# A change to a kernel

A Trainium2 kernel in raw Bass. Each change is traced through the code before it is run; then its result is given, and at the end why.

## The inputs

From the reference program:

~~~python
D_MODEL = 1024
BATCH = 1
SEQ = 256
DEPTH = 2
PLE_DIM = 256
NORM_EPS = 1e-6
N_EVEN = (DEPTH + 1) // 2
N_ODD = DEPTH // 2
CHUNK = 64
MIX_WIDTH = D_MODEL
GLA_HEADS = 4
GLA_DV = MIX_WIDTH // (2 * GLA_HEADS)
GLA_DK = GLA_DV // 2
GLA_GATE_RANK = 16
GLA_GATE_NORM = 16.0
RET_HEADS = 4
RET_DV = MIX_WIDTH // (2 * RET_HEADS)
RET_DK = RET_DV // 2
ROPE_BASE = 10000.0
EVEN_SPLIT_SIZES = (GLA_HEADS * GLA_DK, GLA_HEADS * GLA_DK, GLA_HEADS * GLA_DV, GLA_HEADS * GLA_DV, GLA_GATE_RANK, RET_HEADS * RET_DK, RET_HEADS * RET_DK, RET_HEADS * RET_DV, RET_HEADS * RET_DV)
EVEN_PROJ = sum(EVEN_SPLIT_SIZES)
POOL_WINDOWS = (2, 4, 8, 16)
POOL_GROUPS = 4
POOL_WIDTH = MIX_WIDTH // 2
POOL_GROUP_WIDTH = POOL_WIDTH // POOL_GROUPS
S5_H = 16
S5_P = 64
S5_WIDTH = MIX_WIDTH - POOL_WIDTH
S5_GROUPS = S5_WIDTH // S5_H
DT_MIN = 1e-3
DT_MAX = 1e-1
PEER_HEADS = 8
PEER_NKEYS = 128
PEER_EXPERTS = PEER_NKEYS * PEER_NKEYS
PEER_TOPK = 16
PEER_DKEY = 256
PEER_BLOCK = 128
~~~

The reference program's inputs, by name, type and shape:

~~~text
x: float32 [1, 256, 1024]
p: float32 [2, 1, 256, 256]
positions: int32 [256]
norm_mix_w: float32 [2, 1024]
norm_ffn_w: float32 [2, 1024]
norm_ple_w: float32 [2, 1024]
final_norm_w: float32 [1024]
ev_w_in: float32 [1, 1024, 3088]
ev_gla_w_up: float32 [1, 16, 256]
ev_gla_b_up: float32 [1, 256]
ev_gla_norm_w: float32 [1, 128]
ev_ret_norm_w: float32 [1, 512]
ev_w_out: float32 [1, 1024, 1024]
od_w_in: float32 [1, 1024, 1024]
od_pool_w: float32 [1, 4, 128, 128]
od_pool_scale: float32 [1, 512]
od_s5_a_re: float32 [1, 32, 64]
od_s5_a_im: float32 [1, 32, 64]
od_s5_log_dt: float32 [1, 32]
od_s5_b_re: float32 [1, 32, 64, 16]
od_s5_b_im: float32 [1, 32, 64, 16]
od_s5_c_re: float32 [1, 32, 16, 64]
od_s5_c_im: float32 [1, 32, 16, 64]
od_s5_d: float32 [1, 32, 16]
od_s5_w_glu: float32 [1, 512, 512]
od_s5_b_glu: float32 [1, 512]
od_w_out: float32 [1, 1024, 1024]
peer_w_q: float32 [2, 1024, 2048]
peer_sub_keys: float32 [2, 8, 2, 128, 128]
peer_u: float32 [2, 16384, 1024]
peer_v: float32 [2, 16384, 1024]
ple_w_proj: float32 [2, 256, 1024]
ple_w_gate: float32 [2, 1024, 1024]
~~~

## The kernel

This version passes the check below. Parts that the changes do not touch are left out, as marked.

~~~python
from contextlib import ExitStack
import numpy as np
import concourse.bass as bass
from concourse import mybir
ALU = mybir.AluOpType
ACT = mybir.ActivationFunctionType
F32 = mybir.dt.float32
F32R = mybir.dt.float32r
I32 = mybir.dt.int32
U32 = mybir.dt.uint32
AX_X = mybir.AxisListType.X
P = 128
SEQ = 256
NB = SEQ // P
D = 1024
DC = D // P
DEPTH = 2
EPS = 1e-6
CHUNK = 64
HEADS = 8
HD = 64
PAIRS = HEADS // 2
GATE_RANK = 16
GATE_NORM = 16.0
NKEYS = 128
TOPK = 16
PH = 8
HP = 2 * PH
PLE = 256
S5_TILES = 16
AHEAD = 36
NG = SEQ // 4
WINDOWS = (2, 4, 8, 16)
TWO_PI = 2.0 * np.pi
ROUND = 1.5 * 2.0 ** 23
# ... lines 36 to 38 left out
PI_LOW = 3.1415925
LOWEST = -3.4e38
OUTPUTS = []
def plan_outputs():
    def add(taker, *names):
        OUTPUTS.extend((n, taker) for n in names)
    def transposed(site):
        add("dve", *[f"xnT{site}.{i}" for i in range(4)])
    def peer(layer):
        add("act", *[f"q{layer}.{i}" for i in range(8)])
        add("act", *[f"scores{layer}.{i}" for i in range(8)])
        add("act", *[f"routes{layer}.{i}" for i in range(2)])
    def ple(layer):
        add("act", *[f"gate{layer}.{i}" for i in range(4)])
        add("dve", *[f"ple{layer}.{i}" for i in range(4)])
# ... lines 54 to 71 left out
    for half in range(2):
# ... lines 73 to 81 left out
NUMBER = {name: n for n, (name, _) in enumerate(OUTPUTS)}
RANK = {name: sum(t == taker for _, t in OUTPUTS[:n]) for n, (name, taker) in enumerate(OUTPUTS)}
CONST = {}
def constants():
# ... lines 86 to 89 left out
    scale = HD ** -0.5
# ... lines 91 to 99 left out
    parts = [
        ("ident", np.eye(P)), ("iota", np.tile(p, (P, 1))), ("iota16", np.tile(p[:16], (P, 1))),
        ("gend", gend), ("kdec", kdec), ("freq", np.tile(freq, (P, 1))),
        ("retmask", retmask.reshape(P, -1)), ("qdec", qdec.reshape(P, -1)), ("starts", np.tile(starts, (P, 1))),
        ("time", np.tile(t, (P, 1))),
# ... lines 105 to 109 left out
    count = np.stack([1.0 / np.minimum(t + 1.0, w) for w in WINDOWS])
    return (np.concatenate([a for _, a in parts], axis=1).astype(np.float32),
            np.tile(count.reshape(1, -1), (P, 1)).astype(np.float32))
NCONST = constants()[0].shape[1]
COL = {}
# ... lines 115 to 118 left out
NCOL = sum(w for _, w in COL.values())
SITES = ("mix0", "ffn0", "ple0", "mix1", "ffn1", "ple1")
def program(nc, consts, counts, cols, rows, pos, x, pT, w_even, w_ra, w_up, w_out0, w_odd, w_pool, s5_b, s5_c,
            w_glu, w_out1, w_q, keys, u_tab, v_tab, w_ple, w_gate, out):
    with ExitStack() as ctx:
        def sb(name, shape, dt=F32):
            return ctx.enter_context(nc.sbuf_tensor(name, shape, dt))
        def sem(name):
            return ctx.enter_context(nc.semaphore(name))
        banks = [ctx.enter_context(nc.psum_tensor(f"bank{i}", [P, 512], F32)) for i in range(8)]
        big = sb("big", [P, 32768])
        raw = sb("raw", [P, 4096])
# ... lines 131 to 136 left out
        routesT = sb("routesT", [P, 3, SEQ])
        small = sb("small", [P, 600])
        def C(name):
            a, b = CONST[name]
            return cst[:, a:b]
        def K(name, i=0, n=None):
            a, w = COL[name]
            return col[:, a + i:a + (i + n if n else w)]
        def region(base, a, n):
            return base[:, a:a + n]
# ... lines 147 to 159 left out
        s_odd = sem("w_odd_loaded")
        s_s5 = sem("s5_loaded")
        s_late = sem("glu_pool_loaded")
        s_u = [sem(f"u_loaded{i}") for i in range(2)]
        s_v = [sem(f"v_loaded{i}") for i in range(2)]
        s_out = sem("out_stored")
        pe_out = sem("pe_output")
        taken = {"act": sem("act_took"), "dve": sem("dve_took")}
# ... lines 168 to 190 left out
        s_best = sem("best_minus_max")
        s_exp = sem("best_exp")
        s_route = sem("routes_ready")
        s_ab = sem("onehot_ready")
        s_wps = sem("w_psum_ready")
        s_wsb = sem("w_ready")
        s_wmul = sem("w_times_hidden")
        s_xh = sem("x_high_ready")
        s_xl = sem("x_low_ready")
        s_uh = sem("u_high_ready")
        s_ul = sem("u_low_ready")
        s_uused = sem("u_halves_used")
        s_vh = sem("v_high_ready")
        s_vl = sem("v_low_ready")
        s_vused = sem("v_halves_used")
# ... lines 206 to 220 left out
        count = {}
        def done(eng, ins, s):
            count[s] = count.get(s, 0) + 1
            ins.then_inc(s, 1)
            eng.wait_ge(s, count[s])
        def took(eng, ins, who):
            done(eng, ins, taken[who])
        def output(pe, name):
            n = NUMBER[name]
            if n >= 8:
                before, taker = OUTPUTS[n - 8]
                pe.wait_ge(taken[taker], RANK[before] + 1)
            return banks[n % 8]
        def arrive(eng, name):
            eng.wait_ge(pe_out, NUMBER[name] + 1)
            return banks[NUMBER[name] % 8]
        def ready(eng, name):
            eng.wait_ge(taken[dict(OUTPUTS)[name]], RANK[name] + 1)
        wring = [region(big, 4096 * i, 4096).rearrange("p (c n) -> p c n", c=DC) for i in range(3)]
        at = [12288]
        def place(n):
            a = at[0]
            at[0] += n
            assert at[0] <= 32768, at[0]
            return region(big, a, n)
# ... lines 246 to 248 left out
        QT = place(1024).rearrange("p (q t) -> p q t", q=PAIRS)
        KT = place(1024).rearrange("p (q t) -> p q t", q=PAIRS)
        QI = place(1024).rearrange("p (q t) -> p q t", q=PAIRS)
        KI = place(1024).rearrange("p (b f) -> p b f", b=NB)
        Vf = place(2048)
        V = Vf.rearrange("p (b f) -> p b f", b=NB)
        MT = Vf.rearrange("p (c t) -> p c t", c=DC)
        SGf = place(2048)
        SG = SGf.rearrange("p (b f) -> p b f", b=NB)
        qrf = place(2048)
        QKB = qrf[:, 0:1024].rearrange("p (b f) -> p b f", b=NB)
        ROT = qrf[:, 1024:2048].rearrange("p (b f) -> p b f", b=NB)
        SQ = qrf
        ST = place(1024).rearrange("p (b h i) -> p b h i", b=NB, h=HEADS)
        STATE = place(1536).rearrange("p (n q e) -> p n q e", n=3, q=PAIRS)
        Of = place(2048)
        O = Of.rearrange("p (b f) -> p b f", b=NB)
# ... lines 266 to 275 left out
        SGL = region(big, 2560, 1024).rearrange("p (c t) -> p c t", c=4)
        PM = region(big, 3584, 1024).rearrange("p (c t) -> p c t", c=4)
        P1 = region(big, 4608, 1024).rearrange("p (c t) -> p c t", c=4)
        P2 = region(big, 5632, 1024).rearrange("p (c t) -> p c t", c=4)
        INV = region(big, 6656, 1024).rearrange("p (c t) -> p c t", c=4)
        cosE = region(big, 8192, 2048).rearrange("p (j t) -> p j t", j=8)
        sinE = region(big, 10240, 2048).rearrange("p (j t) -> p j t", j=8)
        VS = region(big, 12288, 4096)
        YS = region(big, 16384, 4096)
        WS = region(big, 20480, 4096)
# ... lines 286 to 288 left out
        UC = region(big, 27648, 1024).rearrange("p (c t) -> p c t", c=4)
        UD = region(big, 28672, 1024).rearrange("p (c t) -> p c t", c=4)
        MT1 = region(big, 29696, 2048).rearrange("p (c t) -> p c t", c=DC)
        Z = region(big, 31744, 1024).rearrange("p (c t) -> p c t", c=4)
        YD = SGL
        wq = region(big, 0, 16384).rearrange("p (c n) -> p c n", c=DC)
        qT = region(big, 16384, 4096).rearrange("p (g t) -> p g t", g=HP)
        SC = region(big, 20480, 4096).rearrange("p (b g k) -> p b g k", b=NB, g=HP)
        keysT = region(big, 24576, 2048).rearrange("p (g k) -> p g k", g=HP)
        CAND = region(big, 26624, 2048).rearrange("p (h c) -> p h c", h=PH)
        EQ = region(big, 28672, 2048)
        tk = [region(big, 30720 + 256 * i, 256) for i in range(8)]
        W = big[:, :].rearrange("p (b t) -> p b t", t=SEQ)
        OH = xnT[:, :, :].rearrange("p c t -> p (c t)").rearrange("p (b w t k) -> p b w t k", b=2, w=2, t=4)
        PF = [xnT[:, i, :] for i in range(2)]
        xh = halves[:, 0:2048].rearrange("p (c t) -> p c t", c=DC)
        xl = halves[:, 2048:4096].rearrange("p (c t) -> p c t", c=DC)
        uh, ul, vh, vl = [[halves[:, 4096 + 1024 * k + 512 * i:4608 + 1024 * k + 512 * i] for i in range(2)]
                          for k in range(4)]
        ph, pl = [[halves[:, 8192 + 512 * k + 256 * i:8448 + 512 * k + 256 * i] for i in range(2)] for k in range(2)]
        halves_of = [(uh, ul), (vh, vl)]
        uraw = [raw[:, 1024 * i:1024 * i + 1024] for i in range(2)]
        vraw = [raw[:, 2048 + 1024 * i:3072 + 1024 * i] for i in range(2)]
        wgate = region(big, 0, 8192).rearrange("p (c n) -> p c n", c=DC)
        wple = region(big, 8192, 2048).rearrange("p (c n) -> p c n", c=2)
        pTs = region(big, 10240, 512).rearrange("p (c t) -> p c t", c=2)
        GT = region(big, 12288, 2048).rearrange("p (b f) -> p b f", b=NB)
        def sm(i, n):
            return small[:, i:i + n]
        def over_b(eng, body, start, stop):
            pairs = (stop - start) // 2
            with eng.Fori(0, pairs) as it:
                for k in range(2):
                    body(it * 2 + (start + k), it + (start + k) // 2, (start + k) % 2)
            if (stop - start) % 2:
                body(stop - 1, (stop - 1) // 2, (stop - 1) % 2)
        def after(eng, s, value):
            if not isinstance(value, int) or value > 0:
                eng.wait_ge(s, value)
        block = ctx.enter_context(nc.Block())
        @block.sync
        def _(sp):
            sp.dma_start(h[:, :, :], x).then_inc(s_x, 16)
            sp.dma_start(cst[:, :], consts).then_inc(s_const, 16)
            sp.dma_start(col[:, :], cols).then_inc(s_const, 16)
            sp.dma_start(posi[:, :], pos).then_inc(s_const, 16)
            sp.dma_start(wra, w_ra).then_inc(s_wra, 16)
            sp.dma_start(wup, w_up).then_inc(s_up, 16)
            for g in range(3):
                sp.dma_start(wring[g], w_even[g]).then_inc(s_win[g], 16)
            sp.dma_start(mix_row, rows[:, 0:D]).then_inc(s_row, 16)
            for g in range(3, 6):
                sp.wait_ge(pe_out, NUMBER[("kaT", "va.1", "ga.1")[g - 3]] + 1)
                sp.dma_start(wring[g % 3], w_even[g]).then_inc(s_win[g % 3], 16)
            for i in range(2):
                sp.wait_ge(pe_out, NUMBER[("qkb.1", "vb.1")[i]] + 1)
                sp.dma_start(wout0[i], w_out0[:, 4 * i:4 * i + 4, :]).then_inc(s_wout, 16)
            for layer in range(DEPTH):
                if layer:
                    sp.wait_ge(taken["dve"], RANK["ple0.3"] + 1)
                    sp.dma_start(wodd, w_odd).then_inc(s_odd, 16)
                    sp.dma_start(s5b, s5_b).then_inc(s_s5, 16)
                    sp.dma_start(s5c, s5_c).then_inc(s_s5, 16)
                    sp.dma_start(wout1[0], w_out1[:, 0:4, :]).then_inc(s_wout, 16)
                    sp.wait_ge(pe_out, NUMBER["udT.1"] + 1)
                    sp.dma_start(wglu, w_glu).then_inc(s_late, 16)
                    sp.dma_start(wpool, w_pool).then_inc(s_late, 16)
                    sp.dma_start(INV, counts).then_inc(s_late, 16)
                    sp.wait_ge(s_xst, 2)
                    sp.dma_start(wout1[1], w_out1[:, 4:8, :]).then_inc(s_wout, 16)
                sp.wait_ge(pe_out, NUMBER[f"mix{layer}.3"] + 1)
                for q in range(2):
                    sp.dma_start(wq[:, 4 * q:4 * q + 4, :], w_q[layer, :, 4 * q:4 * q + 4, :]).then_inc(s_wq, 16)
                sp.dma_start(keysT, keys[layer]).then_inc(s_keys, 16)
                for s in range(2):
                    sp.dma_start(uraw[s], u_tab[layer, s]).then_inc(s_u[s], 16)
                    sp.dma_start(vraw[s], v_tab[layer, s]).then_inc(s_v[s], 16)
                b0 = NKEYS * layer
                def load_u(b, s):
                    sp.wait_ge(s_ul, b * 2 + (2 * b0 - 2))
                    sp.dma_start(uraw[s], u_tab[layer, bass.ds(b, 1)].rearrange("o p n -> p (o n)")).then_inc(s_u[s], 16)
                def load_v(b, s):
                    sp.wait_ge(s_vl, b * 2 + (2 * b0 - 2))
                    sp.dma_start(vraw[s], v_tab[layer, bass.ds(b, 1)].rearrange("o p n -> p (o n)")).then_inc(s_v[s], 16)
                def load_both(b, h_, s):
                    load_u(b + 1, 1 - s)
                    load_v(b, s)
                over_b(sp, lambda b, h_, s: load_u(b, s), 2, AHEAD + 2)
                over_b(sp, lambda b, h_, s: load_v(b, s), 2, AHEAD + 1)
                over_b(sp, load_both, AHEAD + 1, NKEYS - 1)
                load_v(NKEYS - 1, 1)
                sp.wait_ge(s_p, NKEYS * (layer + 1))
                sp.dma_start(wgate, w_gate[layer]).then_inc(s_ple, 16)
                sp.dma_start(wple, w_ple[layer]).then_inc(s_ple, 16)
                sp.dma_start(pTs, pT[layer]).then_inc(s_ple, 16)
            sp.dma_start(final_row, rows[:, D:2 * D]).then_inc(s_row, 16)
            sp.wait_ge(s_fin, 2)
            sp.dma_start(out, xs).then_inc(s_out, 16)
            sp.wait_ge(s_out, 16)
        @block.tensor
        def _(pe):
            def emit(name, ins):
                ins.then_inc(pe_out, 1)
            def transpose_norm(site):
                for i in range(4):
                    B, c0 = i // 2, 4 * (i % 2)
                    pe.wait_ge(s_xs, 2 * site + B + 1)
                    o = output(pe, f"xnT{site}.{i}")
                    for c in range(4):
                        last = pe.transpose(o[:, c * P:(c + 1) * P], xs[:, B, (c0 + c) * P:(c0 + c + 1) * P], ident)
                    emit(f"xnT{site}.{i}", last)
                ready(pe, f"xnT{site}.3")
            def product(o, pairs):
                for i, (a, b) in enumerate(pairs):
                    last = pe.matmul(o, a, b, start=(i == 0), stop=(i == len(pairs) - 1))
                return last
            def tokens_by(name, lhs, rhs, n=DC):
                for i in range(4):
                    B, hf = i // 2, i % 2
                    o = output(pe, f"{name}.{i}")
                    emit(name, product(o[:, :], [(lhs[:, c, B * P:(B + 1) * P], rhs(c)[:, 512 * hf:512 * hf + 512])
                                                 for c in range(n)]))
# ... lines 411 to 478 left out
                def dst(p, hh):
                    return o[CHUNK * p:CHUNK * p + CHUNK, P * (hh % 4):P * (hh % 4) + P]
# ... lines 481 to 507 left out
            for layer in range(DEPTH):
# ... lines 509 to 577 left out
                def hidden(b, s, bank_free, hi=uh, lo=ul):
                    after(pe, bank_free, b + (b0 - 1))
                    for half in range(2):
                        pe.wait_ge(s_ul, b * 2 + (2 * b0 + half + 1))
                        for c in range(4):
                            u_hi, u_lo = [u[half][:, c * P:(c + 1) * P] for u in (hi, lo)]
                            x_hi, x_lo = xh[:, 4 * half + c, :], xl[:, 4 * half + c, :]
                            pe.matmul(banks[s][:, 0:SEQ], u_lo, x_hi, start=(half == 0 and c == 0), stop=False)
                            pe.matmul(banks[s][:, 0:SEQ], u_hi, x_lo, start=False, stop=False)
                            last = pe.matmul(banks[s][:, 0:SEQ], u_hi, x_hi, start=False, stop=(half == 1 and c == 3))
                        last.then_inc(s_uused, 1)
                def gated(b, s, first=False, final=False, hi=vh, lo=vl):
                    pe.wait_ge(s_p, b + (b0 + 1))
                    for hf in range(2):
                        pe.wait_ge(s_vl, b * 2 + (2 * b0 + hf + 1))
                        for B in range(NB):
                            acc = banks[4 + 2 * B + hf][:, :]
                            p_hi, p_lo = [x[s][:, B * P:(B + 1) * P] for x in (ph, pl)]
                            pe.matmul(acc, p_lo, hi[hf], start=first, stop=False, skip_group_check=True)
                            pe.matmul(acc, p_hi, lo[hf], start=False, stop=False, skip_group_check=True)
                            last = pe.matmul(acc, p_hi, hi[hf], start=False, stop=final, skip_group_check=True)
                        last.then_inc(s_vused, 1)
                ready(pe, f"scores{layer}.7")
                pe.wait_ge(s_xl, layer + 1)
                for b in range(2):
                    hidden(b, b, s_gelu, *halves_of[b])
                over_b(pe, lambda b, h_, s: hidden(b, s, s_gelu, *halves_of[s]), 2, AHEAD)
                pe.wait_ge(s_gelu, b0 + AHEAD)
                for B in range(NB):
                    pe.wait_ge(s_route, NB * layer + B + 1)
# ... lines 608 to 610 left out
                    emit("routes", last)
                ready(pe, f"routes{layer}.1")
                def gate_group(g, k, first):
                    pe.wait_ge(s_ab, g + (NG * layer + 1))
                    if not first:
                        pe.wait_ge(s_wmul, g + (NG * layer - 3))
                    for t in range(4):
                        last = pe.matmul(banks[k][:, P * t:P * t + P], OH[:, k % 2, 0, t, :], OH[:, k % 2, 1, t, :],
                                         start=True, stop=True)
                    last.then_inc(s_wps, 1)
                for g in range(4):
                    gate_group(g, g, True)
                with pe.Fori(1, NG // 4) as it:
                    for k in range(4):
                        gate_group(it * 4 + k, k, False)
                pe.wait_ge(s_wmul, NG * (layer + 1))
                gated(0, 0, True, False, *halves_of[0])
                over_b(pe, lambda b, h_, s: gated(b, s, False, False, *halves_of[s]), 1, AHEAD - 1)
                def both(b, h_, s):
                    hidden(b + 1, 1 - s, s_p)
                    gated(b, s)
# ... lines 632 to 639 left out
        def _(act):
            def step(ins):
                done(act, ins, a_step)
            def copy_out(name, dst, src=None, func=ACT.Copy, **kw):
                o = arrive(act, name)
                took(act, act.activation(dst, (o[:, :] if src is None else src(o)), func, **kw), "act")
            def norm_rstd(site):
                act.wait_ge(s_var, site + 1)
                done(act, act.activation(sm(4, 2), sm(2, 2), ACT.Sqrt), s_rstd)
# ... lines 649 to 692 left out
            for layer in range(DEPTH):
                if layer:
# ... lines 695 to 711 left out
                    for half in range(2):
                        act.wait_ge(s_ang, half + 1)
                        ang = YS[:, 0:2048]
                        act.activation(sinE.rearrange("p j t -> p (j t)"), ang, ACT.Sin).then_inc(s_sin, 1)
                        act.activation(cosE.rearrange("p j t -> p (j t)"), ang, ACT.Sin, scale=0.5).then_inc(s_sin, 1)
                    ready(act, "ys.1")
                    done(act, act.activation(Z.rearrange("p c t -> p (c t)"), YD.rearrange("p c t -> p (c t)"),
# ... lines 719 to 730 left out
                if layer:
                    act.wait_ge(s_uused, 2 * NKEYS * layer)
                done(act, act.activation(xh, xnT[:, :, :], ACT.Copy), s_xh)
                for m in range(8):
                    copy_out(f"q{layer}.{m}", qT[:, 2 * m:2 * m + 2, :].rearrange("p g t -> p (g t)"))
                for i in range(8):
                    B, g0 = i // 4, 4 * (i % 4)
                    copy_out(f"scores{layer}.{i}", SC[:, B, g0:g0 + 4, :].rearrange("p g k -> p (g k)"))
                b0 = NKEYS * layer
                def high(b, h_, s, raws, loaded, parts, signal, used, back=1):
                    act.wait_ge(loaded[s], h_ * 16 + (8 * b0 + 16))
                    for half in range(2):
                        after(act, used, b * 2 + (2 * b0 + half + 1 - 2 * back))
                        act.activation(parts[half], raws[s][:, 512 * half:512 * half + 512], ACT.Copy).then_inc(signal, 1)
                def high_u(b, h_, s):
                    high(b, h_, s, uraw, s_u, uh, s_uh, s_uused)
                def high_v(b, h_, s):
                    high(b, h_, s, vraw, s_v, vh, s_vh, s_vused)
                def high_u_ahead(b, h_, s):
                    high(b, h_, s, uraw, s_u, halves_of[s][0], s_uh, s_uused, 2)
                def high_v_ahead(b, h_, s):
                    high(b, h_, s, vraw, s_v, halves_of[s][0], s_vh, s_vused, 2)
                def gelu(b, s, dst):
                    act.wait_ge(s_uused, b * 2 + (2 * b0 + 2))
                    act.activation(dst, banks[s][:, 0:SEQ], ACT.Gelu).then_inc(s_gelu, 1)
                def ahead(b, h_, s):
                    high_u_ahead(b + 1, h_ + s, 1 - s)
                    gelu(b, s, big[:, bass.ds(b * SEQ, SEQ)])
                act.wait_ge(pe_out, NUMBER[f"q{layer}.7"] + 1)
                high_u_ahead(0, 0, 0)
                for b in range(2):
                    ahead(b, 0, b)
                over_b(act, ahead, 2, AHEAD - 1)
                gelu(AHEAD - 1, (AHEAD - 1) % 2, big[:, (AHEAD - 1) * SEQ:AHEAD * SEQ])
                act.wait_ge(s_best, NB * (layer + 1))
                done(act, act.activation(tk[4], tk[4], ACT.Exp), s_exp)
                for B in range(NB):
                    o = arrive(act, f"routes{layer}.{B}")
                    took(act, act.activation(routesT[:, :, B * P:(B + 1) * P],
                                             o[:, 0:384].rearrange("p (k t) -> p k t", k=3), ACT.Copy), "act")
                with act.Fori(0, NG // 4) as it:
                    for k in range(4):
                        act.wait_ge(s_wps, it * 4 + (NG * layer + k + 1))
                        act.activation(W[:, AHEAD:NKEYS, bass.ds(it * 16 + 4 * k, 4)],
                                       banks[k][:, :].rearrange("p (t b) -> p b t", t=4)[:, AHEAD:NKEYS, :],
                                       ACT.Copy).then_inc(s_wsb, 1)
                for b in range(2):
                    high_v_ahead(b, 0, b)
                over_b(act, high_v_ahead, 2, AHEAD - 1)
                act.wait_ge(s_vused, 2 * b0 + 2 * (AHEAD - 1))
                high_u(AHEAD, AHEAD // 2, 0)
                high_v_ahead(AHEAD - 1, AHEAD // 2 - 1, 1)
                def gelu_v(b, h_, s):
                    gelu(b, s, banks[s][:, 0:SEQ])
                    high_v(b, h_, s)
                def u_gelu_v(b, h_, s):
                    high_u(b + 1, h_ + s, 1 - s)
                    gelu_v(b, h_, s)
# ... lines 789 to 795 left out
        def _(pool):
            for B in range(NB):
                ready(pool, f"sT.{B}")
                for p in range(2):
                    v = ST[CHUNK * p:CHUNK * p + CHUNK, B, 0:4, :]
                    done(pool, pool.affine_select(out=v, in_=v, compare_op=ALU.is_ge, fill=0.0, base=0,
                                                  pattern=[[0, 4], [1, CHUNK]], channel_multiplier=-1), s_masked_p)
            for layer in range(DEPTH):
                def low_u(b, h_, s):
                    for half in range(2):
                        pool.wait_ge(s_uh, b * 2 + (2 * NKEYS * layer + half + 1))
                        hi, lo = halves_of[s]
                        pool.tensor_tensor(lo[half], uraw[s][:, 512 * half:512 * half + 512], hi[half].bitcast(F32),
                                           ALU.subtract).then_inc(s_ul, 1)
                over_b(pool, low_u, 0, AHEAD)
        @block.vector
        def _(dve):
            def step(ins):
                done(dve, ins, v_step)
            def bcast(ap, shape, axis):
                return ap.unsqueeze(axis).to_broadcast(shape)
            def norm_scale(site):
                for B in range(NB):
                    step(dve.tensor_tensor_reduce(xs[:, B, :], h[:, B, :], h[:, B, :], 1.0, 0.0, ALU.mult, ALU.add,
                                                  sm(B, 1)))
                step(dve.tensor_scalar(sm(0, 2), sm(0, 2), 1.0 / D, EPS, ALU.mult, ALU.add))
                done(dve, dve.reciprocal(sm(2, 2), sm(0, 2)), s_var)
                dve.wait_ge(s_rstd, site + 1)
            def norm(site):
                norm_scale(site)
                for B in range(NB):
                    done(dve, dve.tensor_scalar(xs[:, B, :], h[:, B, :], sm(4 + B, 1), None, ALU.mult), s_xs)
                for i in range(4):
                    B, c0 = i // 2, 4 * (i % 2)
                    o = arrive(dve, f"xnT{site}.{i}")
                    w = K(SITES[site], c0, 4)
                    took(dve, dve.tensor_tensor(xnT[:, c0:c0 + 4, B * P:(B + 1) * P],
                                                o[:, :].rearrange("p (c t) -> p c t", c=4),
                                                bcast(w, [P, 4, P], 2), ALU.mult), "dve")
            def add_to_h(name):
                for i in range(4):
                    o = arrive(dve, f"{name}.{i}")
                    hv = h[:, i // 2, 512 * (i % 2):512 * (i % 2) + 512]
                    took(dve, dve.tensor_tensor(hv, hv, o[:, :], ALU.add), "dve")
            def reduce_angle(ang, k):
                step(dve.tensor_scalar(k, ang, 1.0 / TWO_PI, ROUND, ALU.mult, ALU.add))
                step(dve.tensor_scalar(k, k, -ROUND, None, ALU.add))
                for c in (C1, C2, C3):
                    step(dve.scalar_tensor_tensor(out=ang, in0=k, scalar=-c, in1=ang, op0=ALU.mult, op1=ALU.add))
                return dve.tensor_scalar(ang, ang, PI_LOW, -PI_LOW, ALU.min, ALU.max)
# ... lines 846 to 953 left out
            for layer in range(DEPTH):
# ... lines 955 to 989 left out
                    def angles(half):
                        a3 = YS[:, 0:2048].rearrange("p (j t) -> p j t", j=8)
                        step(dve.tensor_tensor(a3, bcast(C("time"), [P, 8, SEQ], 1),
                                               bcast(sm(132 + 8 * half, 8), [P, 8, SEQ], 2), ALU.mult))
                        done(dve, reduce_angle(YS[:, 0:2048], YS[:, 2048:4096]), s_ang)
# ... lines 995 to 1107 left out
                def onehots(g, k, first):
                    if not first:
                        dve.wait_ge(s_wps, g + (NG * layer - 1))
                    for t in range(4):
                        dve.tensor_scalar(OH[:, k % 2, 0, t, :], iota, routesT[:, 0, bass.ds(g * 4 + t, 1)],
                                          routesT[:, 2, bass.ds(g * 4 + t, 1)], ALU.is_equal, ALU.mult)
                    dve.tensor_tensor(OH[:, k % 2, 1, :, :], bcast(iota, [P, 4, NKEYS], 1),
                                      bcast(routesT[:, 1, bass.ds(g * 4, 4)], [P, 4, NKEYS], 2),
                                      ALU.is_equal).then_inc(s_ab, 1)
                def times_hidden(g, k):
                    dve.wait_ge(s_wsb, g + (NG * layer + 1))
                    wv = W[:, 0:AHEAD, bass.ds(g * 4, 4)]
                    dve.tensor_tensor(wv, banks[k][:, :].rearrange("p (t b) -> p b t", t=4)[:, 0:AHEAD, :], wv,
                                      ALU.mult).then_inc(s_wmul, 1)
# ... lines 1122 to 1130 left out
                    times_hidden(g, g % 4)
                b0 = NKEYS * layer
                dve.wait_ge(s_wmul, NG * (layer + 1))
                def low(b, s, raws, hi, lo, from_act, signal):
                    for half in range(2):
                        dve.wait_ge(from_act, b * 2 + (2 * b0 + half + 1))
                        dve.tensor_tensor(lo[half], raws[s][:, 512 * half:512 * half + 512], hi[half].bitcast(F32),
                                          ALU.subtract).then_inc(signal, 1)
                def two_parts(b, s, src):
                    dve.tensor_copy(ph[s], src).then_inc(s_pf, 1)
                    dve.wait_ge(s_pf, b + (b0 + 1))
                    dve.tensor_tensor(pl[s], src, ph[s].bitcast(F32), ALU.subtract).then_inc(s_p, 1)
                def stored(b, h_, s):
                    after(dve, s_vused, b * 2 + (2 * b0 - 2))
                    two_parts(b, s, W[:, bass.ds(b, 1), :].rearrange("p o t -> p (o t)"))
                    low(b, s, vraw, *halves_of[s], s_vh, s_vl)
                def gate_and_v(b, h_, s):
                    dve.wait_ge(s_gelu, b + (b0 + 1))
                    dve.wait_ge(s_vused, b * 2 + (2 * b0 - 2))
                    dve.tensor_tensor(PF[s], banks[s][:, 0:SEQ], W[:, bass.ds(b, 1), :].rearrange("p o t -> p (o t)"),
                                      ALU.mult).then_inc(s_pm, 1)
                    dve.wait_ge(s_pm, b + ((NKEYS - AHEAD) * layer - AHEAD + 1))
                    two_parts(b, s, PF[s])
                    low(b, s, vraw, vh, vl, s_vh, s_vl)
                def u_gate_v(b, h_, s):
                    low(b + 1, 1 - s, uraw, uh, ul, s_uh, s_ul)
                    gate_and_v(b, h_, s)
                for b in range(2):
                    stored(b, 0, b)
                over_b(dve, stored, 2, AHEAD - 1)
                low(AHEAD, 0, uraw, uh, ul, s_uh, s_ul)
                stored(AHEAD - 1, None, 1)
                over_b(dve, u_gate_v, AHEAD, NKEYS - 1)
                gate_and_v(NKEYS - 1, None, 1)
                dve.wait_ge(s_vused, 2 * NKEYS * (layer + 1))
                for i in range(4):
                    hv = h[:, i // 2, 512 * (i % 2):512 * (i % 2) + 512]
# ... lines 1168 to 1181 left out
def kernel(x, p, positions, norm_mix_w, norm_ffn_w, norm_ple_w, final_norm_w,
# ... lines 1183 to 1188 left out
    def arr(a):
        return np.asarray(a)
    def tiles(a):
        a = arr(a)
        return a.reshape(-1, P, a.shape[-1]).transpose(1, 0, 2)
    def column(a):
        return arr(a).reshape(-1, P).T
# ... lines 1196 to 1204 left out
    rows = np.concatenate([np.tile(arr(ev_gla_norm_w)[0], 4), arr(ev_ret_norm_w)[0], arr(final_norm_w)])
# ... lines 1206 to 1213 left out
    data = {
        "consts": consts, "counts": counts.reshape(P, 4, SEQ), "cols": cols, "rows": np.tile(rows, (P, 1)),
# ... lines 1216 to 1232 left out
    args = {n[3:]: nc.dram_tensor(n, a.shape, mybir.dt.from_np(a.dtype), kind="ExternalInput").ap()
            for n, a in data.items()}
    out = nc.dram_tensor("out", (1, SEQ, D), F32, kind="ExternalOutput").ap()
# ... lines 1236 to 1239 left out
~~~

## The check

Each version is built for the chip and then run in the instruction-level simulator with its race detector on. The run must end, and the outputs must be finite and agree with the reference within bounds. A version can fail by a data race, a semaphore race, a deadlock, NaN or inf, wrong values, a read of memory that it has not written, or a refusal by the build. The simulator fills memory that was never written with NaN and refuses most reads of bytes that still belong to an earlier tile.

## Change 1, to the kernel above

~~~diff
--- before.py
+++ after.py
@@ -28,7 +28,7 @@
 HP = 2 * PH
 PLE = 256
 S5_TILES = 16
-AHEAD = 36
+AHEAD = 40
 NG = SEQ // 4
 WINDOWS = (2, 4, 8, 16)
 TWO_PI = 2.0 * np.pi
@@ -160,8 +160,7 @@
         s_odd = sem("w_odd_loaded")
         s_s5 = sem("s5_loaded")
         s_late = sem("glu_pool_loaded")
-        s_u = [sem(f"u_loaded{i}") for i in range(2)]
-        s_v = [sem(f"v_loaded{i}") for i in range(2)]
+        s_raw = [sem(f"table_slot_loaded{i}") for i in range(4)]
         s_out = sem("out_stored")
         pe_out = sem("pe_output")
         taken = {"act": sem("act_took"), "dve": sem("dve_took")}
@@ -191,7 +190,10 @@
         s_best = sem("best_minus_max")
         s_exp = sem("best_exp")
         s_route = sem("routes_ready")
-        s_ab = sem("onehot_ready")
+        s_first = sem("first_onehots_ready")
+        s_second = sem("second_onehots_ready")
+        s_far = sem("second_distances_ready")
+        s_near = sem("second_distances_absolute")
         s_wps = sem("w_psum_ready")
         s_wsb = sem("w_ready")
         s_wmul = sem("w_times_hidden")
@@ -307,21 +309,22 @@
                           for k in range(4)]
         ph, pl = [[halves[:, 8192 + 512 * k + 256 * i:8448 + 512 * k + 256 * i] for i in range(2)] for k in range(2)]
         halves_of = [(uh, ul), (vh, vl)]
-        uraw = [raw[:, 1024 * i:1024 * i + 1024] for i in range(2)]
-        vraw = [raw[:, 2048 + 1024 * i:3072 + 1024 * i] for i in range(2)]
+        slot = [raw[:, 1024 * i:1024 * i + 1024] for i in range(4)]
+        assert AHEAD % 4 == 0
+        LOADS = AHEAD // 4 * 2 + (NKEYS - AHEAD) // 2
         wgate = region(big, 0, 8192).rearrange("p (c n) -> p c n", c=DC)
         wple = region(big, 8192, 2048).rearrange("p (c n) -> p c n", c=2)
         pTs = region(big, 10240, 512).rearrange("p (c t) -> p c t", c=2)
         GT = region(big, 12288, 2048).rearrange("p (b f) -> p b f", b=NB)
         def sm(i, n):
             return small[:, i:i + n]
-        def over_b(eng, body, start, stop):
-            pairs = (stop - start) // 2
-            with eng.Fori(0, pairs) as it:
-                for k in range(2):
-                    body(it * 2 + (start + k), it + (start + k) // 2, (start + k) % 2)
-            if (stop - start) % 2:
-                body(stop - 1, (stop - 1) // 2, (stop - 1) % 2)
+        def over_b(eng, body, start, stop, n=2):
+            turns = (stop - start) // n
+            with eng.Fori(0, turns) as it:
+                for k in range(n):
+                    body(it * n + (start + k), it + (start + k) // n, (start + k) % n)
+            for b in range(start + turns * n, stop):
+                body(b, b // n, b % n)
         def after(eng, s, value):
             if not isinstance(value, int) or value > 0:
                 eng.wait_ge(s, value)
@@ -360,22 +363,29 @@
                 for q in range(2):
                     sp.dma_start(wq[:, 4 * q:4 * q + 4, :], w_q[layer, :, 4 * q:4 * q + 4, :]).then_inc(s_wq, 16)
                 sp.dma_start(keysT, keys[layer]).then_inc(s_keys, 16)
-                for s in range(2):
-                    sp.dma_start(uraw[s], u_tab[layer, s]).then_inc(s_u[s], 16)
-                    sp.dma_start(vraw[s], v_tab[layer, s]).then_inc(s_v[s], 16)
                 b0 = NKEYS * layer
+                def load(table, b, k, written, count):
+                    after(sp, written, count)
+                    sp.dma_start(slot[k], table[layer, bass.ds(b, 1)].rearrange("o p n -> p (o n)")).then_inc(s_raw[k], 16)
                 def load_u(b, s):
-                    sp.wait_ge(s_ul, b * 2 + (2 * b0 - 2))
-                    sp.dma_start(uraw[s], u_tab[layer, bass.ds(b, 1)].rearrange("o p n -> p (o n)")).then_inc(s_u[s], 16)
+                    load(u_tab, b, s, s_ul, b * 2 + (2 * b0 - 2))
                 def load_v(b, s):
-                    sp.wait_ge(s_vl, b * 2 + (2 * b0 - 2))
-                    sp.dma_start(vraw[s], v_tab[layer, bass.ds(b, 1)].rearrange("o p n -> p (o n)")).then_inc(s_v[s], 16)
+                    load(v_tab, b, 2 + s, s_vl, b * 2 + (2 * b0 - 2))
                 def load_both(b, h_, s):
                     load_u(b + 1, 1 - s)
                     load_v(b, s)
-                over_b(sp, lambda b, h_, s: load_u(b, s), 2, AHEAD + 2)
-                over_b(sp, lambda b, h_, s: load_v(b, s), 2, AHEAD + 1)
-                over_b(sp, load_both, AHEAD + 1, NKEYS - 1)
+                for b in range(4):
+                    load(u_tab, b, b, s_ul, 0)
+                over_b(sp, lambda b, h_, k: load(u_tab, b, k, s_ul, b * 2 + (2 * b0 - 6)), 4, AHEAD, 4)
+                for b in range(4):
+                    load(v_tab, b, b, s_ul, 2 * b0 + 2 * (AHEAD - 4 + b + 1))
+                over_b(sp, lambda b, h_, k: load(v_tab, b, k, s_vl, b * 2 + (2 * b0 - 6)), 4, AHEAD, 4)
+                load(u_tab, AHEAD, 0, s_vl, 2 * b0 + 2 * (AHEAD - 3))
+                load(u_tab, AHEAD + 1, 1, s_vl, 2 * b0 + 2 * (AHEAD - 2))
+                load(v_tab, AHEAD, 2, s_vl, 2 * b0 + 2 * (AHEAD - 1))
+                load_u(AHEAD + 2, 0)
+                load(v_tab, AHEAD + 1, 3, s_vl, 2 * b0 + 2 * AHEAD)
+                over_b(sp, load_both, AHEAD + 2, NKEYS - 1)
                 load_v(NKEYS - 1, 1)
                 sp.wait_ge(s_p, NKEYS * (layer + 1))
                 sp.dma_start(wgate, w_gate[layer]).then_inc(s_ple, 16)
@@ -611,7 +621,8 @@
                     emit("routes", last)
                 ready(pe, f"routes{layer}.1")
                 def gate_group(g, k, first):
-                    pe.wait_ge(s_ab, g + (NG * layer + 1))
+                    for rows_ready in (s_first, s_second):
+                        pe.wait_ge(rows_ready, g + (NG * layer + 1))
                     if not first:
                         pe.wait_ge(s_wmul, g + (NG * layer - 3))
                     for t in range(4):
@@ -737,30 +748,31 @@
                     B, g0 = i // 4, 4 * (i % 4)
                     copy_out(f"scores{layer}.{i}", SC[:, B, g0:g0 + 4, :].rearrange("p g k -> p (g k)"))
                 b0 = NKEYS * layer
-                def high(b, h_, s, raws, loaded, parts, signal, used, back=1):
-                    act.wait_ge(loaded[s], h_ * 16 + (8 * b0 + 16))
+                def high(b, k, turn, parts, signal, used, back):
+                    act.wait_ge(s_raw[k], turn * 16 + 16 * (LOADS * layer + 1))
                     for half in range(2):
                         after(act, used, b * 2 + (2 * b0 + half + 1 - 2 * back))
-                        act.activation(parts[half], raws[s][:, 512 * half:512 * half + 512], ACT.Copy).then_inc(signal, 1)
+                        act.activation(parts[half], slot[k][:, 512 * half:512 * half + 512], ACT.Copy).then_inc(signal, 1)
+                def high_u_ahead(b, q, k):
+                    high(b, k, q, halves_of[k % 2][0], s_uh, s_uused, 2)
+                def high_v_ahead(b, q, k):
+                    high(b, k, q + AHEAD // 4, halves_of[k % 2][0], s_vh, s_vused, 2)
                 def high_u(b, h_, s):
-                    high(b, h_, s, uraw, s_u, uh, s_uh, s_uused)
+                    high(b, s, h_, uh, s_uh, s_uused, 1)
                 def high_v(b, h_, s):
-                    high(b, h_, s, vraw, s_v, vh, s_vh, s_vused)
-                def high_u_ahead(b, h_, s):
-                    high(b, h_, s, uraw, s_u, halves_of[s][0], s_uh, s_uused, 2)
-                def high_v_ahead(b, h_, s):
-                    high(b, h_, s, vraw, s_v, halves_of[s][0], s_vh, s_vused, 2)
+                    high(b, 2 + s, h_, vh, s_vh, s_vused, 1)
                 def gelu(b, s, dst):
                     act.wait_ge(s_uused, b * 2 + (2 * b0 + 2))
                     act.activation(dst, banks[s][:, 0:SEQ], ACT.Gelu).then_inc(s_gelu, 1)
-                def ahead(b, h_, s):
-                    high_u_ahead(b + 1, h_ + s, 1 - s)
-                    gelu(b, s, big[:, bass.ds(b * SEQ, SEQ)])
+                def ahead(b, q, k):
+                    high_u_ahead(b + 1, q + (k + 1) // 4, (k + 1) % 4)
+                    gelu(b, k % 2, big[:, bass.ds(b * SEQ, SEQ)])
                 act.wait_ge(pe_out, NUMBER[f"q{layer}.7"] + 1)
+                act.preload_act_table(ACT.Gelu)
                 high_u_ahead(0, 0, 0)
                 for b in range(2):
                     ahead(b, 0, b)
-                over_b(act, ahead, 2, AHEAD - 1)
+                over_b(act, ahead, 2, AHEAD - 1, 4)
                 gelu(AHEAD - 1, (AHEAD - 1) % 2, big[:, (AHEAD - 1) * SEQ:AHEAD * SEQ])
                 act.wait_ge(s_best, NB * (layer + 1))
                 done(act, act.activation(tk[4], tk[4], ACT.Exp), s_exp)
@@ -768,18 +780,34 @@
                     o = arrive(act, f"routes{layer}.{B}")
                     took(act, act.activation(routesT[:, :, B * P:(B + 1) * P],
                                              o[:, 0:384].rearrange("p (k t) -> p k t", k=3), ACT.Copy), "act")
-                with act.Fori(0, NG // 4) as it:
+                def second_rows(g, k, before):
+                    rows_ = OH[:, k % 2, 1, :, :]
+                    act.wait_ge(s_far, g + (NG * layer + 1))
+                    act.activation(rows_, rows_, ACT.Abs).then_inc(s_near, 1)
+                    if before:
+                        act.wait_ge(s_wps, g + (NG * layer - 1))
+                        gates_out(g - 2, (k - 2) % 4)
+                    act.wait_ge(s_near, g + (NG * layer + 1))
+                    act.activation(rows_, rows_, ACT.Relu, scale=-1.0, bias=1.0).then_inc(s_second, 1)
+                def gates_out(g, k):
+                    act.activation(W[:, AHEAD:NKEYS, bass.ds(g * 4, 4)],
+                                   banks[k][:, :].rearrange("p (t b) -> p b t", t=4)[:, AHEAD:NKEYS, :],
+                                   ACT.Copy).then_inc(s_wsb, 1)
+                for g in range(4):
+                    second_rows(g, g, g >= 2)
+                with act.Fori(1, NG // 4) as it:
                     for k in range(4):
-                        act.wait_ge(s_wps, it * 4 + (NG * layer + k + 1))
-                        act.activation(W[:, AHEAD:NKEYS, bass.ds(it * 16 + 4 * k, 4)],
-                                       banks[k][:, :].rearrange("p (t b) -> p b t", t=4)[:, AHEAD:NKEYS, :],
-                                       ACT.Copy).then_inc(s_wsb, 1)
+                        second_rows(it * 4 + k, k, True)
+                for g in range(NG - 2, NG):
+                    act.wait_ge(s_wps, NG * layer + g + 1)
+                    gates_out(g, g % 4)
+                act.preload_act_table(ACT.Gelu)
                 for b in range(2):
                     high_v_ahead(b, 0, b)
-                over_b(act, high_v_ahead, 2, AHEAD - 1)
+                over_b(act, high_v_ahead, 2, AHEAD - 1, 4)
                 act.wait_ge(s_vused, 2 * b0 + 2 * (AHEAD - 1))
                 high_u(AHEAD, AHEAD // 2, 0)
-                high_v_ahead(AHEAD - 1, AHEAD // 2 - 1, 1)
+                high_v_ahead(AHEAD - 1, AHEAD // 4 - 1, 3)
                 def gelu_v(b, h_, s):
                     gelu(b, s, banks[s][:, 0:SEQ])
                     high_v(b, h_, s)
@@ -801,13 +829,27 @@
                     done(pool, pool.affine_select(out=v, in_=v, compare_op=ALU.is_ge, fill=0.0, base=0,
                                                   pattern=[[0, 4], [1, CHUNK]], channel_multiplier=-1), s_masked_p)
             for layer in range(DEPTH):
-                def low_u(b, h_, s):
+                def low_u(b, q, k):
+                    hi, lo = halves_of[k % 2]
                     for half in range(2):
                         pool.wait_ge(s_uh, b * 2 + (2 * NKEYS * layer + half + 1))
-                        hi, lo = halves_of[s]
-                        pool.tensor_tensor(lo[half], uraw[s][:, 512 * half:512 * half + 512], hi[half].bitcast(F32),
+                        pool.tensor_tensor(lo[half], slot[k][:, 512 * half:512 * half + 512], hi[half].bitcast(F32),
                                            ALU.subtract).then_inc(s_ul, 1)
-                over_b(pool, low_u, 0, AHEAD)
+                over_b(pool, low_u, 0, AHEAD, 4)
+                ready(pool, f"routes{layer}.1")
+                def distances(g, k, first):
+                    if not first:
+                        pool.wait_ge(s_wps, g + (NG * layer - 1))
+                    pool.tensor_tensor(OH[:, k % 2, 1, :, :], C("iota").unsqueeze(1).to_broadcast([P, 4, NKEYS]),
+                                       routesT[:, 1, bass.ds(g * 4, 4)].unsqueeze(2).to_broadcast([P, 4, NKEYS]),
+                                       ALU.subtract).then_inc(s_far, 1)
+                for g in range(2):
+                    distances(g, g, True)
+                with pool.Fori(0, NG // 4 - 1) as it:
+                    for k in range(2, 6):
+                        distances(it * 4 + k, k, False)
+                for g in range(NG - 2, NG):
+                    distances(g, g, False)
         @block.vector
         def _(dve):
             def step(ins):
@@ -1109,11 +1151,9 @@
                     if not first:
                         dve.wait_ge(s_wps, g + (NG * layer - 1))
                     for t in range(4):
-                        dve.tensor_scalar(OH[:, k % 2, 0, t, :], iota, routesT[:, 0, bass.ds(g * 4 + t, 1)],
-                                          routesT[:, 2, bass.ds(g * 4 + t, 1)], ALU.is_equal, ALU.mult)
-                    dve.tensor_tensor(OH[:, k % 2, 1, :, :], bcast(iota, [P, 4, NKEYS], 1),
-                                      bcast(routesT[:, 1, bass.ds(g * 4, 4)], [P, 4, NKEYS], 2),
-                                      ALU.is_equal).then_inc(s_ab, 1)
+                        ins = dve.tensor_scalar(OH[:, k % 2, 0, t, :], iota, routesT[:, 0, bass.ds(g * 4 + t, 1)],
+                                                routesT[:, 2, bass.ds(g * 4 + t, 1)], ALU.is_equal, ALU.mult)
+                    ins.then_inc(s_first, 1)
                 def times_hidden(g, k):
                     dve.wait_ge(s_wsb, g + (NG * layer + 1))
                     wv = W[:, 0:AHEAD, bass.ds(g * 4, 4)]
@@ -1131,19 +1171,20 @@
                     times_hidden(g, g % 4)
                 b0 = NKEYS * layer
                 dve.wait_ge(s_wmul, NG * (layer + 1))
-                def low(b, s, raws, hi, lo, from_act, signal):
+                def low(b, k, hi, lo, from_act, signal):
                     for half in range(2):
                         dve.wait_ge(from_act, b * 2 + (2 * b0 + half + 1))
-                        dve.tensor_tensor(lo[half], raws[s][:, 512 * half:512 * half + 512], hi[half].bitcast(F32),
+                        dve.tensor_tensor(lo[half], slot[k][:, 512 * half:512 * half + 512], hi[half].bitcast(F32),
                                           ALU.subtract).then_inc(signal, 1)
                 def two_parts(b, s, src):
                     dve.tensor_copy(ph[s], src).then_inc(s_pf, 1)
                     dve.wait_ge(s_pf, b + (b0 + 1))
                     dve.tensor_tensor(pl[s], src, ph[s].bitcast(F32), ALU.subtract).then_inc(s_p, 1)
-                def stored(b, h_, s):
+                def stored(b, q, k):
+                    s = k % 2
                     after(dve, s_vused, b * 2 + (2 * b0 - 2))
                     two_parts(b, s, W[:, bass.ds(b, 1), :].rearrange("p o t -> p (o t)"))
-                    low(b, s, vraw, *halves_of[s], s_vh, s_vl)
+                    low(b, k, *halves_of[s], s_vh, s_vl)
                 def gate_and_v(b, h_, s):
                     dve.wait_ge(s_gelu, b + (b0 + 1))
                     dve.wait_ge(s_vused, b * 2 + (2 * b0 - 2))
@@ -1151,15 +1192,15 @@
                                       ALU.mult).then_inc(s_pm, 1)
                     dve.wait_ge(s_pm, b + ((NKEYS - AHEAD) * layer - AHEAD + 1))
                     two_parts(b, s, PF[s])
-                    low(b, s, vraw, vh, vl, s_vh, s_vl)
+                    low(b, 2 + s, vh, vl, s_vh, s_vl)
                 def u_gate_v(b, h_, s):
-                    low(b + 1, 1 - s, uraw, uh, ul, s_uh, s_ul)
+                    low(b + 1, 1 - s, uh, ul, s_uh, s_ul)
                     gate_and_v(b, h_, s)
                 for b in range(2):
                     stored(b, 0, b)
-                over_b(dve, stored, 2, AHEAD - 1)
-                low(AHEAD, 0, uraw, uh, ul, s_uh, s_ul)
-                stored(AHEAD - 1, None, 1)
+                over_b(dve, stored, 2, AHEAD - 1, 4)
+                low(AHEAD, 0, uh, ul, s_uh, s_ul)
+                stored(AHEAD - 1, None, 3)
                 over_b(dve, u_gate_v, AHEAD, NKEYS - 1)
                 gate_and_v(NKEYS - 1, None, 1)
                 dve.wait_ge(s_vused, 2 * NKEYS * (layer + 1))
~~~

### Trace

1. Hunks in order.
   - `AHEAD` goes from 36 to 40.
   - `s_u` and `s_v` become four `s_raw`. `s_ab` becomes `s_first`, `s_second`, `s_far` and `s_near`.
   - `uraw` and `vraw` become `slot[0..3]` over the same 4096 columns of `raw`, with `LOADS` added. `over_b` takes a stride `n`.
   - sync: table loads are reordered through four slots.
   - PE: `gate_group` waits on two semaphores.
   - ACT: `high` and `ahead` use slots and turns; `second_rows` and `gates_out` are new; two table preloads are added.
   - Pool: `low_u` uses slots; `distances` is new.
   - DVE: `onehots` drops its second half, and `low` and `stored` are re-indexed.

2. `over_b` by hand. For `2, AHEAD - 1, n=4`: turns = 37//4 = 9, the loop covers b = 2..37, and the tail is b = 38 with q = 9, k = 2. At it=0 the four bodies are (2,0,2), (3,0,3), (4,1,0), (5,1,1), so q = b//4 and k = b%4. For `load_both, AHEAD + 2, NKEYS - 1`: 85 values, 42 turns over 42..125, and tail (126,63,0), which loads u127 and v126; `load_v(NKEYS - 1, 1)` adds v127. With n=2, `gated` covers 1..38. No block is missed or doubled.

3. Do load counts match? Each slot gets 10 u loads, 10 v loads, then 44 more (u40, u42.. in slot 0; v41, v43.. in slot 3). `LOADS` = 20 + 44 = 64. `high_v_ahead` for v0 uses turn 10 and waits 16*11, the slot's eleventh load. `high_u(AHEAD, AHEAD // 2, 0)` waits 16*21, and u40 is slot 0's 21st load. v41 in slot 3 has h_=20 and again waits for load 21. Layer 1 begins at 16*65. `ahead` at b=3 (q=0, k=3) asks for u4 at q=1, slot 0; at b=38 it asks for u39 at q=9, slot 3. All agree.

4. Can a load overwrite a live slot?
   - u4 waits `s_ul` ≥ 2, so u0 is finished; u39 waits 72, so u35 is finished.
   - v0 waits 2*37 = 74, so u36 in slot 0 is finished; v3 waits 80.
   - v4 waits `s_vl` ≥ 2; v39 waits 72.
   - u40 into slot 0 waits 74 (v36); u41 into slot 1 waits 76 (v37); v40 into slot 2 waits 78 (v38).
   - `load_u(AHEAD + 2, 0)` waits `s_ul` ≥ 82, which is u40 done.
   - v41 into slot 3 waits `s_vl` ≥ 80 (v39). Then u43 waits 84 (u41) and v42 waits 82 (v40).
   
   The `low` subtraction runs after the ACT copy of the same half, so its increment covers both readers. Each reload of a slot follows the consumption of that slot's load, so two DMAs never fill one `s_raw[k]` together. The Trainium skill's page on DMA warns of exactly that sharing, and here it does not occur.

5. The first four u loads carry count 0, hence no wait. In layer 1, are slots from layer 0 still being read? Sync has passed `taken["dve"]` for `ple0.3`. DVE reaches that after its last `low`, whose `s_vh` waits cover ACT's reads. Closed by program order and those waits.

6. Does the serial sync queue jam? u42 sits ahead of v41. It needs `low(AHEAD, ...)`, which follows v38 on DVE and needs ACT's `high_u(AHEAD...)` after `s_vused` ≥ 78. PE reaches 78 with v0..v38, all loaded earlier. Then v39, already loaded, gives `s_vl` = 80 and releases v41. Main-loop body b=40 wants u41, already queued, and v40. No cycle.

7. `halves` reuse. `high_v_ahead(0)` writes `uh` with no positive count in layer 0, but ACT has passed `gelu(39)`, which needs `s_uused` ≥ 80. `high_u(40)` overwrites `uh` after v38 was used (78). `high_v(40)` waits `s_vused` 79 and 80, hence v39 used. Parity k%2 follows b%2. `s_ul` changes owner from Pool to DVE at 80; DVE's first increment depends on `s_uh` from ACT after `gelu(39)`, which lies behind PE's wait for 80. Ordered.

8. New one-hot arithmetic. Pool stores iota minus the index, `Abs` makes a distance, and `Relu` with scale -1, bias 1 gives max(0, 1-|d|). For d=0 that is 1, for |d|≥1 it is 0. The old `is_equal` already required exact small integers, so the result is identical.

9. First reads and overlays. Pool waits `ready(pool, f"routes{layer}.1")`; ACT's increment follows both `routesT` copies. Pool has no printed wait for `cst`. Where the constants are first awaited is left out, but the routes come from work that already used `ident` and the like, so the DMA is upstream. `OH` overlays `xnT`; PE waited `s_xl` before the routes product, and that covers the split of `xnT` into `xh` and `xl`. Both operands are SBUF fp32, legal for Pool.

10. `OH` reuse. Pool covers g=0,1, then it=0..14 with k=2..5 gives 2..61, then 62,63. At g=2 it waits `s_wps` ≥ 1, group 0 consumed. At g=63 in layer 0 it waits 62, group 61 consumed. ACT waits `s_far` ≥ g+1, writes `Abs`, waits `s_near` ≥ g+1, and writes `Relu`. PE waits for both `s_first` and `s_second`. The same-engine read after write has its own semaphore.

11. `gates_out` lost its own wait inside; does the caller supply it? In `second_rows(2)` the wait is `s_wps` ≥ 1 before group 0, bank 0. In the loop at it=1, k=0 the group is 4, the wait is 3, and it drains group 2 with (0-2)%4 = 2. Groups 62 and 63 wait 63 and 64. PE refills bank g%4 only after `s_wmul` ≥ g-3, which follows `s_wsb`. ACT and DVE reads of one bank remain serial through `s_wsb`.

12. Does delaying the drain cause a cycle? ACT at g needs PE group g-2; that group needs `s_second` already sent, the DVE rows, and `s_wmul` through g-6. The DVE interleave is partly left out. If DVE multiplied group g straight after `onehots(g)`, ACT would need distances g+1 and g+2, released by PE groups g-1 and g, neither of which needs a later DVE row. Larger lags up to the four banks also progress. No deadlock arises from the printed lines.

13. `AHEAD` = 40 moves stored hidden blocks to columns 0..10239, inside `wq` (0..16383), which PE finished by `q{layer}.7`, awaited by ACT. The selection buffers begin at 16384. `W[:, 40:]` and `W[:, 0:40]` are disjoint. The `s_pm` offset uses `NKEYS - AHEAD` = 88 per layer and stays consistent. Total increments on `s_raw` reach 2048; the semaphore total grows by three.

14. Legality. `Abs` and `Relu` are ordinary ACT functions; the Trainium skill's ScalarE page allows immediate scale and bias. `preload_act_table(ACT.Gelu)` touches no printed tensor. Whether the builder accepts it, and how it supplies bias 1.0, cannot be read here.

15. Weighing. No certain or possible fault was found. The riskiest access is Pool's and ACT's write to `OH[:, k % 2, 1]` while PE drains groups; `pool.wait_ge(s_wps, g + (NG * layer - 1))` closes it. The remaining doubt is the preload call and the unseen DVE interleave. The forecast is a pass.

Verdict before the run: it passes the check (chance of passing: 84 in 100).

### Result

The version passed the check.

## Why change 1 passed

A near version failed with a data race:

~~~text
RaceCondition: Single-core race (core 0)
WRITE(small) without proper synchronization with prior op READ(small) which is Pool instruction #101, but this WRITE is only synchronized with Pool instructions through #100.
Prior Instruction I-4096 :  PL TensorScalarPtr wait:S[second_indices_in_place]>=1 out=[dt.float32@xnT_set+512:[[2048, 128], [1, 128]]] in=[dt.float32@cst_set+128:[[1206, 128], [1, 128]], dt.float32@small_set+460:[[600, 128], [1, 1]]] op0=AluOpType.is_equal reverse0=False op1=AluOpType.bypass reverse1=False apply_transpose=False is_tensor_scalar_addr=False is_scalar_tensor_tensor=False is_tensor_tensor_scan=False negate_second_output=False 
[cut]
~~~

From that version to this one (the hunks that bear on the fault; 4 others are left out):

~~~diff
--- before.py
+++ after.py
@@ -193,7 +193,6 @@
         s_first = sem("first_onehots_ready")
         s_second = sem("second_onehots_ready")
-        s_index = sem("second_indices_in_place")
-        s_last = sem("last_onehots_ready")
-        s_far = sem("last_distances_ready")
+        s_far = sem("second_distances_ready")
+        s_near = sem("second_distances_absolute")
         s_wps = sem("w_psum_ready")
         s_wsb = sem("w_ready")
@@ -840,17 +838,17 @@
                 over_b(pool, low_u, 0, AHEAD, 4)
                 ready(pool, f"routes{layer}.1")
-                def second(g, k, first):
+                def distances(g, k, first):
                     if not first:
                         pool.wait_ge(s_wps, g + (NG * layer - 1))
-                    pool.tensor_copy(sm(460, 2), routesT[:, 1, bass.ds(g * 4, 2)]).then_inc(s_index, 1)
-                    pool.wait_ge(s_index, g + (NG * layer + 1))
-                    for t in range(2):
-                        ins = pool.tensor_scalar(OH[:, k % 2, 1, t, :], C("iota"), sm(460 + t, 1), None, ALU.is_equal)
-                    ins.then_inc(s_second, 1)
-                for g in range(4):
-                    second(g, g, g < 2)
-                with pool.Fori(1, NG // 4) as it:
-                    for k in range(4):
-                        second(it * 4 + k, k, False)
+                    pool.tensor_tensor(OH[:, k % 2, 1, :, :], C("iota").unsqueeze(1).to_broadcast([P, 4, NKEYS]),
+                                       routesT[:, 1, bass.ds(g * 4, 4)].unsqueeze(2).to_broadcast([P, 4, NKEYS]),
+                                       ALU.subtract).then_inc(s_far, 1)
+                for g in range(2):
+                    distances(g, g, True)
+                with pool.Fori(0, NG // 4 - 1) as it:
+                    for k in range(2, 6):
+                        distances(it * 4 + k, k, False)
+                for g in range(NG - 2, NG):
+                    distances(g, g, False)
         @block.vector
         def _(dve):
~~~

The easiest place to break was Pool running ahead of its own earlier readers. Here `distances` keeps no scratch. It reads `C("iota")` and `routesT` and writes straight into `OH[:, k % 2, 1, :, :]`, which alternates between two halves. `pool.wait_ge(s_wps, g + (NG * layer - 1))` holds group g until PE has consumed group g-2. PE had itself waited for `s_second`, so ACT's `Abs` and `Relu` on that half are finished as well.

The near version put indices in one scratch, `sm(460, 2)`, for every group. Its message shows a read of `small_set+460` after `wait:S[second_indices_in_place]>=1`, which is group 0 in layer 0. The racing write is likely group 1's `pool.tensor_copy(sm(460, 2), ...)`. Groups 0 and 1 have no `s_wps` wait, and `s_index` covers only the copy. From g=2 the `s_wps` wait proves group g-2's reads, still one group short for a single-buffered scratch.

The deciding rule comes from the message: a write must be synchronized with the earlier read even when both are Pool instructions. On a chip (not run) the overlap is likely harmless. All operands span the same 128 partitions, and the Trainium skill's GPSIMD page has each core finish its share before starting the next instruction.

The trace in hindsight. Step 10 decided it, with step 15 naming the same access and wait: at g=2 the wait is 1, and at g=63 it is 62, which proves group 61 consumed. Steps 4 and 11 close the other two real risks, slot reloads and the PSUM drain; their counts (72, 74 to 80, 82, 84; 3, 63, 64) recount correctly.



Step 9 inferred that the constants had arrived, step 12 reasoned without the left-out DVE interleave, and step 14 left `preload_act_table(ACT.Gelu)` and the immediate bias 1.0 open. The pass settles those for the build and the simulator, not for the chip. The trace did not mention that `distances` avoids any per-group scratch, which is what separates it from the near version.

To carry over. When per-group work moves to another engine, compare each temporary's buffer count with the group its wait proves finished: a wait for group g-2 protects a two-half buffer but not one scratch shared by all groups. Under this checker a same-engine overwrite of an earlier Pool instruction's operand needs such a wait or an explicit drain too.
